# A change to a kernel

A Trainium2 kernel in Tile. Each change is traced through the code before it is run; then its result is given, and at the end why.

## The inputs

From the reference program:

~~~python
D_MODEL = 1024
BATCH = 1
SEQ = 1024
DEPTH = 1
DEC_BATCH = 8
DEC_SEQ = 4
PAST_LEN = 4096
PAGE_SIZE = 128
ATTN_WIDTH = D_MODEL // 2
HEAD_DIM = 64
N_HEADS = ATTN_WIDTH // HEAD_DIM
N_KV_HEADS = 2
GROUP = N_HEADS // N_KV_HEADS
KV_WIDTH = N_KV_HEADS * HEAD_DIM
WINDOW = 128
POOL_WIDTH = D_MODEL - ATTN_WIDTH
POOL_WINDOWS = (2, 4, 8, 16)
N_POOL_GROUPS = len(POOL_WINDOWS)
POOL_GROUP_WIDTH = POOL_WIDTH // N_POOL_GROUPS
POOL_STATE = max(POOL_WINDOWS) - 1
IN_WIDTH = ATTN_WIDTH + 2 * KV_WIDTH + POOL_WIDTH
MIX_WIDTH = ATTN_WIDTH + POOL_WIDTH
D_FF = ((8 * D_MODEL + 3 * 256 - 1) // (3 * 256)) * 256
PLE_DIM = 256
EPS = 1e-6
kernel_name = "hymba_pool_swa_sink_decoder_step"
_drawn_inputs = setup_inputs
def setup_inputs(seed: int = 0) -> dict:
    key = jax.random.key(seed)
    ks = jax.random.split(key, 24)
    f32 = jnp.float32
    def nrm(k, shape, scale):
        return jax.random.normal(k, shape, f32) * scale
    def gain(k, shape):
        return 1.0 + 0.1 * jax.random.normal(k, shape, f32)
    return {
        "x_prompt": nrm(ks[0], (BATCH, SEQ, D_MODEL), 1.0),
        "x_sample": nrm(ks[1], (DEC_BATCH, DEC_SEQ, D_MODEL), 1.0),
        "p_prompt": nrm(ks[2], (DEPTH, BATCH, SEQ, PLE_DIM), 1.0),
        "p_sample": nrm(ks[3], (DEPTH, DEC_BATCH, DEC_SEQ, PLE_DIM), 1.0),
        "cache_k": nrm(ks[4], (DEPTH, DEC_BATCH, WINDOW, N_KV_HEADS, HEAD_DIM), 1.0),
        "cache_v": nrm(ks[5], (DEPTH, DEC_BATCH, WINDOW, N_KV_HEADS, HEAD_DIM), 1.0),
        "state_pool": nrm(ks[6], (DEPTH, DEC_BATCH, POOL_STATE, POOL_WIDTH), 1.0),
        "norm_mix_pre": gain(ks[7], (DEPTH, D_MODEL)),
        "norm_mix_post": gain(ks[8], (DEPTH, D_MODEL)),
        "norm_ffn_pre": gain(ks[9], (DEPTH, D_MODEL)),
        "norm_ffn_post": gain(ks[10], (DEPTH, D_MODEL)),
        "w_in": nrm(ks[11], (DEPTH, D_MODEL, IN_WIDTH), D_MODEL ** -0.5),
        "w_out": nrm(ks[12], (DEPTH, MIX_WIDTH, D_MODEL), MIX_WIDTH ** -0.5),
        "attn_sinks": nrm(ks[13], (DEPTH, N_HEADS), 0.5),
        "w_pool": nrm(ks[14], (DEPTH, N_POOL_GROUPS, POOL_GROUP_WIDTH, POOL_GROUP_WIDTH), POOL_GROUP_WIDTH ** -0.5),
        "pool_scale": gain(ks[15], (DEPTH, POOL_WIDTH)),
        "w_gate": nrm(ks[16], (DEPTH, D_MODEL, D_FF), D_MODEL ** -0.5),
        "w_up": nrm(ks[17], (DEPTH, D_MODEL, D_FF), D_MODEL ** -0.5),
        "w_down": nrm(ks[18], (DEPTH, D_FF, D_MODEL), D_FF ** -0.5),
        "w_ple": nrm(ks[19], (DEPTH, PLE_DIM, D_MODEL), PLE_DIM ** -0.5),
        "w_ple_gate": nrm(ks[20], (DEPTH, D_MODEL, D_MODEL), D_MODEL ** -0.5),
    }
def setup_inputs(seed=0):
    import zlib
    import numpy as np
    out = dict(_drawn_inputs(seed))
    spreads = {}
    factors = {'attn_sinks': 8.0}
    for name, (base, spread) in spreads.items():
        noise = np.random.default_rng([zlib.crc32(name.encode()), seed]).standard_normal(out[name].shape)
        drawn = base * np.exp(spread * noise) if base else spread * noise
        out[name] = __import__('jax').numpy.asarray(drawn.astype(out[name].dtype))
    for name, factor in factors.items():
        out[name] = (out[name] * factor).astype(out[name].dtype)
    return out
~~~

## The kernel

This version passes the check below. Parts that the changes do not touch are left out, as marked.

~~~python
from contextlib import ExitStack
import numpy as np
import concourse.bass as bass
import concourse.tile as tile
from concourse import mybir
from concourse._compat import with_exitstack
from concourse.masks import make_identity
F32 = mybir.dt.float32
F32R = mybir.dt.float32r
AF = mybir.ActivationFunctionType
ALU = mybir.AluOpType
AX = mybir.AxisListType
P = 128
D = 1024
KC = D // P
SEQ = 1024
NDEC, DSEQ = 8, 4
T = SEQ + NDEC * DSEQ
G = 3
N = T // G
NS = (N,) * G
OFF = tuple(N * g for g in range(G + 1))
NX = N
TB = 3
WIN = 128
NB = SEQ // WIN
PW = (2, 4, 8, 16)
PST = 15
FFC = 22
SLAB = 4
NSLAB = FFC // SLAB
REST = FFC - SLAB * NSLAB
AHEAD = 3
LOOK = 4
PLE = 256
EPS = 1e-6
NEG = -1.0e30
UPRE = 16
UEXT = PST + DSEQ
ULEN = UPRE + SEQ + NDEC * UEXT
W_PAIRS = 4
W_RAW = 3
WARM = 8
A_SLOTS = 30
# ... lines 45 to 77 left out
):
    nc = tc.nc
    te, ve, se, ge = nc.tensor, nc.vector, nc.scalar, nc.gpsimd
    cpool = ctx.enter_context(tc.tile_pool(name="cpool", bufs=1))
    wpool = ctx.enter_context(tc.tile_pool(name="wpool", bufs=1))
    apool = ctx.enter_context(tc.tile_pool(name="apool", bufs=1))
    spool = ctx.enter_context(tc.tile_pool(name="spool", bufs=2))
    psum = ctx.enter_context(tc.tile_pool(name="psum", bufs=8, space=bass.MemoryType.PSUM))
    dpool = ctx.enter_context(tc.tile_pool(name="dpool", bufs=1, space=bass.MemoryType.DRAM))
    cnt = [0]
    def nm(s):
        cnt[0] += 1
        return f"{s}{cnt[0]}"
    def act_tile(shape, dt=F32, s="a"):
        return apool.tile(shape, dt, tag="a", bufs=A_SLOTS, name=nm(s))
    def half(g, dt=F32, s="h"):
        return act_tile([P, 4, NS[g]], dt, s)
    pinned = [False]
    def mt(out, src):
        ins = te.transpose(out, src, ident)
        if pinned[0]:
            tc.keep_in_program_order(ins)
    def mm(*args, **kw):
        ins = te.matmul(*args, **kw)
        if pinned[0]:
            tc.keep_in_program_order(ins)
    def bank():
        return psum.tile([P, 512], F32, tag="b", name=nm("b"))
    def tmp(n, s="t", dt=F32):
        return spool.tile([P, n], dt, tag="tmp", bufs=6, name=nm(s), padded_shape=[P, NX])
    def const(shape, src=None, s="c", dt=F32):
        t = cpool.tile(shape, dt, name=nm(s))
        if src is not None:
            nc.scalar.dma_start(t, src)
        return t
# ... lines 113 to 118 left out
    for i in range(TB - 1):
        ge.tensor_copy(diag[:, i, :], ident)
    ge.memset(diag[:, TB - 1, :], 0.0)
    ge.tensor_copy(diag[:, TB - 1, : P - lap], ident[:, lap:])
    ones = const([P, P])
    ge.memset(ones, 1.0)
    ones_r = const([P, P], dt=F32R)
    ge.tensor_copy(ones_r, ones)
    epst = const([P, 1])
    ge.memset(epst, EPS)
    plan = []
    fixed = [False]
    def fix(ins):
        if fixed[0]:
            tc.keep_in_program_order(ins)
    def split(hi, lo, src):
        fix(se.copy(hi, src))
        fix(ve.tensor_tensor(lo, src, hi.bitcast(F32), op=ALU.subtract))
    raws, pairs = {}, {}
    def w_load(j):
        if j >= len(plan) or j in raws:
            return
        src, shape = plan[j]
        t = wpool.tile(shape, F32, tag="wr", bufs=W_RAW, name=nm("wr"))
        nc.sync.dma_start(t, src)
        raws[j] = t
    def w_tile(shape, s):
        return wpool.tile(shape, F32R, tag="wp", bufs=2 * W_PAIRS, name=nm(s))
    def w_split(j):
        if j >= len(plan) or j in pairs:
            return
        w_load(j)
        shape = plan[j][1]
        hi, lo = w_tile(shape, "wh"), w_tile(shape, "wl")
        split(hi, lo, raws[j])
        pairs[j] = (hi, lo)
    lazy = [False]
    def weights(j, ahead=W_PAIRS - 1):
        for i in range(j, j + (0 if lazy[0] else ahead) + 1):
            w_split(i)
            w_load(i + 1)
        return pairs[j]
    def add_plan(src, shape):
        plan.append((src, shape))
        return len(plan) - 1
    U0 = [add_plan(w_in[6 + c], [P, KC, P]) for c in range(4)]
    WK = add_plan(w_in[0], [P, KC, P])
    WV = add_plan(w_in[1], [P, KC, P])
    WQ = [add_plan(w_in[2 + c], [P, KC, P]) for c in range(4)]
    WOP = [add_plan(w_out_a[1, j], [P, 4, 256]) for j in range(2)]
    WOA, WO = [[], []], [[None] * 4, [None] * 4]
# ... lines 170 to 174 left out
    ITEMS = []
    def item(kind, *js):
        ITEMS.append((kind, js))
        return len(ITEMS) - 1
    def direct_item(src, shape=(P, KC, P)):
        return item("direct", add_plan(src, list(shape)))
    def half_item(src):
        return item("half", add_plan(src, [P, KC, P]))
    def small_item(src):
        return item("small", add_plan(src, [P, 2, 256]))
    def seven_items(a1, a2, small=None):
        jg = direct_item(a1)
        more = () if small is None else (small_item(small),)
        ju = half_item(a2)
        return (jg, ju, item("sums", jg, ju), *more)
    STEPS = []
    def step(kind, *args):
        STEPS.append((kind, args))
    def s_one(s, i):
        c = SLAB * s + i
        step("one", s, i, (direct_item(w_gu[c, 0]), direct_item(w_gu[c, 1])))
    def s_pair(s, i):
        c = SLAB * s + i
        step("pair", s, i, seven_items(w_gu[c, 0], w_gu[c, 1]))
    def s_dn_one(s, *ts):
        for t in ts:
            step("dn_one", s, t, direct_item(w_dn[s, t // 2, t % 2]))
    def s_dn_pair(s, j):
        step("dn_pair", s, j, seven_items(w_dn[s, j, 0], w_dn[s, j, 1]))
    def s_dn_rest(*gs):
        step("dn_rest", gs, [direct_item(w_dl[j], (P, REST, 512)) for j in range(2)])
# ... lines 206 to 210 left out
    step("spill")
    for s in range(NSLAB):
        for i in range(SLAB):
            s_pair(s, i)
            if s == 0 and i < 2:
                s_dn_one(AHEAD - 1, 2 * i, 2 * i + 1)
                if i == 1:
                    step("spill_sums")
            if s and i in (1, 2):
                s_dn_pair(s - 1, i - 1)
    s_pair(NSLAB, 0)
    s_pair(NSLAB, 1)
    step("reload")
    for j in range(2):
        s_dn_pair(NSLAB - 1, j)
    step("combine")
    for s in range(AHEAD, NSLAB):
        for i in range(SLAB):
            s_one(s, i)
# ... lines 230 to 233 left out
    for i in range(REST):
        s_one(NSLAB, i)
        s_dn_one(NSLAB - 1, 2 * i, 2 * i + 1)
    for i in range(KC // 2):
        step("ple_pair", i, seven_items(w_pg[2 * i], w_pg[2 * i + 1], w_ple[i]))
        if i == 0:
            s_dn_rest(2)
    LATE = (6, 7, *range(6))
    wp = STEPS[-1][1][1][3]
    for m in LATE:
        if m < 6 and m % 2 == 0:
            wp = small_item(w_ple[m // 2])
        step("ple_one", m, wp, direct_item(w_pg[m]))
    made = {}
    def two_in_one(shape):
        t = w_tile([P, 2, shape[1] * shape[2]], "w2")
        return tuple(t[:, h, :].rearrange("p (a b) -> p a b", a=shape[1]) for h in range(2))
    def need(k, ahead=LOOK):
        for i in range(len(made), min(k + ahead + 1, len(ITEMS))):
# ... lines 253 to 261 left out
            elif kind == "small":
# ... lines 263 to 265 left out
                made[i] = hl
            else:
                made[i] = w_sums(*(raws[ITEMS[j][1][0]] for j in js))
            for kind, js in ITEMS[i + 1 : i + 3]:
# ... lines 270 to 272 left out
    def gemm(ps, ops, start=True, stop=True):
        last = len(ops) - 1
        for i, (wh, wl, xh, xl) in enumerate(ops):
            mm(ps, wh, xh, start=start and i == 0, stop=False)
            mm(ps, wh, xl, start=False, stop=False)
            mm(ps, wl, xh, start=False, stop=stop and i == last)
    def ops8(w, xs):
        wh, wl = w
        return [
            (wh[:, k, :], wl[:, k, :], xs[k // 4][0][:, k % 4, :], xs[k // 4][1][:, k % 4, :])
            for k in range(KC)
        ]
    def rstd_steps(acc):
# ... lines 286 to 290 left out
        sd = spool.tile([P, TB], F32, tag="sd", name=nm("sd"))
        fix(se.activation(sd, sm[:, :TB], AF.Sqrt, bias=epst, scale=1.0 / D))
        fix(ve.reciprocal(sd, sd))
        hl = spool.tile([P, 2, TB], F32R, tag="hl", name=nm("hl"))
        fix(ve.tensor_copy(hl[:, 0], sd))
        fix(ve.tensor_tensor(hl[:, 1], sd, hl[:, 0].bitcast(F32), op=ALU.subtract))
        dgs = []
        dg2 = act_tile([P, 2, TB, P], F32R, "dg")
        for h in range(2):
# ... lines 300 to 305 left out
            dgs.append(dg.rearrange("p i k -> p (i k)"))
        yield 6, 14
        ps = bank()
        for h in range(2):
            mm(ps[:, :n], ones_r, dgs[h][:, :n], start=h == 0, stop=h == 1)
        return ps[:, :n]
    def acc_rows():
        t = act_tile([P, 4, NX], s="acc")
        return [t[:, g, : NS[g]] for g in range(G)]
    def sum_halves(sqs, acc, eng=ve):
        a, b = sqs
        fix(eng.tensor_tensor(a, a, b, op=ALU.add))
        fix(eng.tensor_tensor(a[:, 0:2, :], a[:, 0:2, :], a[:, 2:4, :], op=ALU.add))
        fix(eng.tensor_tensor(acc, a[:, 0, :], a[:, 1, :], op=ALU.add))
    def bc4(r):
        return r.unsqueeze(1).to_broadcast([P, 4, r.shape[1]])
    def load(dst, src):
        tc.keep_in_program_order(nc.sync.dma_start(dst, src))
# ... lines 324 to 328 left out
    def x_load(g, h, n=1):
        xr[g, h] = half(g, s="xr")
        for c in range(0, 4, 4 // n):
            cs = slice(c, c + 4 // n)
            k = slice(4 * h + c, 4 * h + c + 4 // n)
            load(xr[g, h][:, cs, :], x[:, k, OFF[g] : OFF[g + 1]])
    xs, acc1, r1 = [[None] * 2 for _ in range(G)], acc_rows(), [None] * G
    def x_operand(g, h):
        t = xr[g, h]
        hi, lo = half(g, F32R), half(g, F32R)
        for c in range(4):
            gc = gn[:, 0, 4 * h + c : 4 * h + c + 1]
            fix(se.activation(hi[:, c, :], t[:, c, :], AF.Identity, scale=gc))
            fix(
                ve.scalar_tensor_tensor(
                    lo[:, c, :], t[:, c, :], gc, hi[:, c, :].bitcast(F32), op0=ALU.mult, op1=ALU.subtract
                )
            )
        xs[g][h] = hi, lo
    def x_squares(g):
        for h in range(2):
            fix(se.activation(xr[g, h], xr[g, h], AF.Square))
    def x_sums(g):
        sum_halves([xr[g, h] for h in range(2)], acc1[g])
    def u_load(c, h):
        j = U0[c]
        if h == 0:
            shape = plan[j][1]
            raws[j] = act_tile(shape) if c == 3 else wpool.tile(shape, F32, tag="wr", bufs=W_RAW, name=nm("wr"))
        load(raws[j][:, 4 * h : 4 * h + 4, :], plan[j][0][:, 4 * h : 4 * h + 4, :])
    def u_split(c, h):
        j = U0[c]
        if h == 0:
            pairs[j] = w_tile(plan[j][1], "wh"), w_tile(plan[j][1], "wl")
        split(*(t[:, 4 * h : 4 * h + 4, :] for t in pairs[j]), raws[j][:, 4 * h : 4 * h + 4, :])
# ... lines 364 to 391 left out
    for dst, src in ((psc, pscale), (skp, sink_p), (skd, sink_d)):
        load(dst, src)
    wpl = wpool.tile([P, 4, P], F32, tag="wr", bufs=W_RAW, name="wpl")
    nc.sync.dma_start(wpl, w_pool)
    mixp, mixa = [None] * G, [None] * G
    def mix_tiles(g):
        return half(g, F32R, "mh"), half(g, F32R, "ml")
# ... lines 399 to 407 left out
    def toks(a, g):
        lo, hi = UPRE + OFF[g], UPRE + min(SEQ, OFF[g + 1])
        parts = [(a[:, lo:hi], slice(0, hi - lo))]
        if hi - lo < NS[g]:
            d = a[:, UPRE + SEQ : ULEN].rearrange("p (b t) -> p b t", t=UEXT)
            parts.append((d[:, :, PST:], slice(hi - lo, NS[g])))
        return parts
    def like(a, v):
        return a.rearrange("p (b t) -> p b t", t=DSEQ) if len(v.shape) == 3 else a
    us, ups = [], {}
    for c in range(4):
        ue = act_tile([P, ULEN])
        ge.memset(ue[:, 0:UPRE], 0.0)
        us.append(ue)
    def u_decode(c):
        return us[c][:, UPRE + SEQ : ULEN].rearrange("p (b t) -> p b t", t=UEXT)
    def u_prod(c, g, h):
        if h == 0:
            ups[c, g] = bank()
        ps = ups[c, g][:, : NS[g]]
        wh, wl = pairs[U0[c]]
        xh, xl = xs[g][h]
        for k in range(4):
            mm(ps, wh[:, 4 * h + k, :], xh[:, k, :], start=h == 0 and k == 0, stop=False)
            mm(ps, wh[:, 4 * h + k, :], xl[:, k, :], start=False, stop=False)
        for k in range(4):
            mm(ps, wl[:, 4 * h + k, :], xh[:, k, :], start=False, stop=h == 1 and k == 3)
    def u_evict(c, g):
        for v, cols in toks(us[c], g):
            fix(ve.tensor_tensor(v, like(ups[c, g][:, cols], v), like(r1[g][:, cols], v), op=ALU.mult))
    def u_norm(steps, g):
        try:
            next(steps)
        except StopIteration as e:
            fix(se.copy(acc1[g], e.value))
            r1[g] = acc1[g]
# ... lines 444 to 485 left out
    def u_pool(c):
        ue, dec = us[c], u_decode(c)
        ge.tensor_copy(ppo[:, c, :], ue[:, UPRE + SEQ - PST : UPRE + SEQ])
        ge.tensor_copy(pso[:, c], dec[:, :, DSEQ:UEXT])
        s = ue
        two = [act_tile([P, ULEN]) for _ in range(min(2, c + 1))]
        for sh in range(c + 1):
            k = 1 << sh
            s2 = two[sh % 2]
            lo = 2 * k - 1
            ge.tensor_tensor(s2[:, lo:ULEN], s[:, lo:ULEN], s[:, lo - k : ULEN - k], op=ALU.add)
            s = s2
        ge.tensor_tensor(s[:, UPRE : UPRE + 16], s[:, UPRE : UPRE + 16], pfx[:, c, :], op=ALU.mult)
        for g in range(G):
            if mixp[g] is None:
                mixp[g] = mix_tiles(g)
            hi, lo = mixp[g]
            for (sv, cols), (uv, _) in zip(toks(s, g), toks(ue, g)):
                ve.scalar_tensor_tensor(sv, sv, 1.0 / PW[c], uv, op0=ALU.mult, op1=ALU.subtract)
                split(like(hi[:, c, cols], sv), like(lo[:, c, cols], sv), sv)
    def u_mix(c):
        for g in range(G):
            ps = bank()
            hi, lo = mixp[g][0][:, c, :], mixp[g][1][:, c, :]
            gemm(ps[:, : NS[g]], [(wplh[:, c, :], wpll[:, c, :], hi, lo)])
            gc = psc[:, c : c + 1]
            se.activation(hi, ps[:, : NS[g]], AF.Identity, scale=gc)
            ve.scalar_tensor_tensor(lo, ps[:, : NS[g]], gc, hi.bitcast(F32), op0=ALU.mult, op1=ALU.subtract)
    qkv = []
    def project(i, j, g):
        ps = bank()
        gemm(ps[:, : NS[g]], ops8(weights(j), xs[g]))
        ve.tensor_tensor(qkv[i][:, OFF[g] : OFF[g + 1]], ps[:, : NS[g]], r1[g], op=ALU.mult)
    PROJ = [WK, WV, *WQ]
    for i, j in enumerate(PROJ):
        qkv.append(act_tile([P, T]))
        for g in range(G) if j != WQ[-1] else (2, 0):
            project(i, j, g)
        if i < 4:
# ... lines 525 to 532 left out
    for c in range(4):
        n = NDEC * DSEQ
        ge.tensor_copy(qd[:, c * n : (c + 1) * n], qT[c][:, SEQ:])
    ys = [[half(g, s="y"), None] for g in range(G)]
    nc.scalar.dma_start(am, masks)
    nskp, nskd = const([P, 8]), const([P, 2])
    ge.tensor_scalar(nskp, skp, -1.0, None, op0=ALU.mult)
    ge.tensor_scalar(nskd, skd, -1.0, None, op0=ALU.mult)
    vtok, vmix = act_tile([P, NB, P]), act_tile([P, NB, P])
    def v_turned():
        for h in range(2):
# ... lines 544 to 548 left out
            se.copy(vtok[:, 4 * h : 4 * h + 4, :], v)
            ge.tensor_copy(vmix[0:64, 4 * h : 4 * h + 4, :], vtok[0:64, 4 * h : 4 * h + 4, :])
        ge.tensor_copy(vmix[64:P, 1:NB, :], vtok[64:P, 0 : NB - 1, :])
        ps = bank()
        mt(ps[: NDEC * DSEQ, :P], vT[:, SEQ:])
# ... lines 554 to 556 left out
    def put(o, lo_tok, n):
        v = o[:, : 4 * n].rearrange("p (c t) -> p c t", t=n)
        at = lo_tok
        while at < lo_tok + n:
# ... lines 561 to 567 left out
            se.copy(hi[:, :, dst], src)
            ve.tensor_tensor(lo[:, :, dst], src, hi[:, :, dst].bitcast(F32), op=ALU.subtract)
            at += m
    def softmax(t, nh, scale, sk, nsk):
        mx = spool.tile([P, nh], F32, tag="mx", name=nm("mx"))
        ve.tensor_reduce(mx, t, axis=AX.X, op=ALU.max)
        nmx = spool.tile([P, nh], F32, tag="nmx", name=nm("nmx"))
        ve.scalar_tensor_tensor(nmx, mx, -scale, nsk, op0=ALU.mult, op1=ALU.min)
        es = spool.tile([P, nh], F32, tag="es", name=nm("es"))
        ve.tensor_tensor(es, sk, nmx, op=ALU.add)
        se.activation(es, es, AF.Exp)
        sm = spool.tile([P, nh], F32, tag="sm", name=nm("sm"))
        for c in range(nh):
            se.activation(
                t[:, c, :], t[:, c, :], AF.Exp, bias=nmx[:, c : c + 1], scale=scale, accum_out=sm[:, c : c + 1]
            )
        ve.tensor_tensor(sm, sm, es, op=ALU.add)
        ve.reciprocal(sm, sm)
        nk = t.shape[2]
        ge.tensor_tensor(t, t, sm.unsqueeze(2).to_broadcast([P, nh, nk]), op=ALU.mult)
    def m4(i):
        return am[:, i, :].unsqueeze(1).to_broadcast([P, 4, WIN])
    def v4(a):
        return a.rearrange("p (c k) -> p c k", k=WIN)
    def scores(b):
        t = act_tile([P, 8, WIN])
        cur = [bank() for _ in range(2)]
        prv = [bank() for _ in range(2)] if b else None
        for c in range(4):
            for which, at in ((cur, b), (prv, b - 1)):
                if which is None:
                    continue
                for kv in range(2):
                    rows = slice(64 * kv, 64 * kv + 64)
                    mm(
                        which[kv][:, c * WIN : (c + 1) * WIN],
                        qT[c][rows, b * WIN : (b + 1) * WIN],
                        kT[rows, at * WIN : (at + 1) * WIN],
# ... lines 606 to 608 left out
        for kv in range(2):
            tk = t[:, 4 * kv : 4 * kv + 4, :]
            if b:
                se.copy(tk, v4(prv[kv]))
                ve.copy_predicated(tk, m4(0).bitcast(mybir.dt.int32), v4(cur[kv]))
            else:
                ve.tensor_tensor(tk, v4(cur[kv]), m4(1), op=ALU.add)
            hs = slice(4 * kv, 4 * kv + 4)
            softmax(tk, 4, 0.125, skp[:, hs], nskp[:, hs])
        return t
    def turned(b, t):
        ptc = act_tile([P, 8, WIN])
        ptp = act_tile([P, 8, WIN]) if b else None
        for kv in range(2):
            ps = bank()
            hs = slice(4 * kv, 4 * kv + 4)
            for c in range(4):
                mt(ps[:, c * P : (c + 1) * P], t[:, 4 * kv + c, :])
            fix(ve.tensor_tensor(ptc[:, hs, :], v4(ps), m4(2), op=ALU.mult))
            if b:
                fix(ve.tensor_tensor(ptp[:, hs, :], v4(ps), m4(3), op=ALU.mult))
        return ptc, ptp
# ... lines 631 to 655 left out
    NK = NDEC * WIN + NDEC * DSEQ
    def dscores():
        ts = [act_tile([P, 1, NK]) for _ in range(2)]
        for lo, n in ((0, 512), (512, 512), (1024, NDEC * DSEQ)):
            for kv in range(2):
                rows = slice(64 * kv, 64 * kv + 64)
                ps = bank()
                if lo < 1024:
                    k = ckt[rows].rearrange("p b w -> p (b w)")[:, lo : lo + n]
                else:
                    k = kT[rows, SEQ:]
                mm(ps[:, :n], qd[rows], k, start=True, stop=True)
                ve.tensor_tensor(ts[kv][:, 0, lo : lo + n], ps[:, :n], dmt[:, lo : lo + n], op=ALU.add)
        for kv in range(2):
            softmax(ts[kv], 1, 0.125, skd[:, kv : kv + 1], nskd[:, kv : kv + 1])
        return ts
    def dturned(t):
        pt = act_tile([P, NDEC + 1, P])
        for lo in (0, 4, 8):
            ps = bank()
            n = min(4, NDEC + 1 - lo)
            if lo < 8:
                for i in range(n):
                    mt(ps[:, i * P : (i + 1) * P], t[:, 0, (lo + i) * P : (lo + i + 1) * P])
                se.copy(pt[:, lo : lo + n, :], ps.rearrange("p (b c) -> p b c", c=P))
            else:
                mt(ps[: NDEC * DSEQ, :P], t[:, 0, 1024:])
                se.copy(pt[: NDEC * DSEQ, 8, :], ps[: NDEC * DSEQ, :P])
        return pt
    def dvalues(pts, o):
        sides = [slice(64 * kv, 64 * kv + 64) for kv in range(2)]
        def own(a, b):
            return a.rearrange("p (h r) -> p h r", h=4)[:, :, DSEQ * b : DSEQ * (b + 1)]
        for pt, cols in zip(pts, sides):
            mm(o[cols, :P], vdec[:, cols], pt[: NDEC * DSEQ, 8, :], start=True, stop=False)
        for b in range(NDEC):
            for pt, cols in zip(pts, sides):
                mm(own(o[cols, :P], b), cvt[:, b, cols], own(pt[:, b, :], b), start=False, stop=b == NDEC - 1)
    def out_pool(m, g):
        wh, wl = weights(WOP[m // 2], 1)
        cols = slice((m % 2) * P, (m % 2 + 1) * P)
        ps = bank()
        hi, lo = mixp[g]
        gemm(ps[:, : NS[g]], [(wh[:, k, cols], wl[:, k, cols], hi[:, k, :], lo[:, k, :]) for k in range(4)])
        se.copy(ys[g][0][:, m, :], ps[:, : NS[g]])
    acc = acc_rows()
    def squares_into(acc_g, src, first, eng=ve):
        if first:
            se.activation(acc_g, src, AF.Square)
        else:
            sq = tmp(src.shape[-1], "sq")
            se.activation(sq, src, AF.Square)
            eng.tensor_tensor(acc_g, acc_g, sq, op=ALU.add)
    def out_attn(m, g):
        wh, wl = weights(WOA[g != 2][m // 2], 1)
        cols = slice((m % 2) * P, (m % 2 + 1) * P)
        ps = bank()
        hi, lo = mixa[g]
        gemm(ps[:, : NS[g]], [(wh[:, k, cols], wl[:, k, cols], hi[:, k, :], lo[:, k, :]) for k in range(4)])
        yv = ys[g][0][:, m, :]
        ve.tensor_tensor(yv, yv, ps[:, : NS[g]], op=ALU.add)
        squares_into(acc[g], yv, m == 0)
        se.activation(yv, yv, AF.Identity, scale=gn[:, 1, m : m + 1])
    def out_proj(m, g):
        w = weights(WO[g != 2][m], int(g == 2 and m < KC - 1))
        ps = bank()
        if ys[g][1] is None:
            ys[g][1] = half(g, s="y")
        gemm(ps[:, : NS[g]], ops8(w, [mixa[g], mixp[g]]))
        se.activation(ys[g][1][:, m - 4, :], ps[:, : NS[g]], AF.Identity, scale=gn[:, 1, m : m + 1])
        squares_into(acc[g], ps[:, : NS[g]], False)
    pool = [(out_pool, m, g) for h in (0, 2) for g in (2, 0, 1) for m in (h, h + 1)]
    fill = pool[:9]
    for i in range(4):
        fill += [(out_attn, i, 2), (out_proj, 4 + i, 2)]
    fill += pool[9:]
    def filler(n):
        for _ in range(n):
            if fill:
                f, *at = fill.pop(0)
                f(*at)
    order = [6, 7, 5, 0, 1, 2, 3, 4]
    v_turned()
    td = dscores()
    t = scores(order[0])
    project(5, WQ[-1], 1)
    filler(1)
    od = bank()
    pts = [dturned(td[0])]
    filler(1)
    pts.append(dturned(td[1]))
    filler(1)
    ahead = scores(order[1])
    dvalues(pts, od)
    put(od, SEQ, NDEC * DSEQ)
    kse = act_tile([P, NDEC, WIN])
    ge.tensor_copy(kse[:, :, : WIN - DSEQ], ckt[:, :, DSEQ:])
    ge.tensor_copy(kse[:, :, WIN - DSEQ :], kT[:, SEQ:].rearrange("p (b t) -> p b t", t=DSEQ))
    nc.scalar.dma_start(ks_o, kse)
    nc.scalar.dma_start(vs_o, cvt[DSEQ:, :, :])
    nc.scalar.dma_start(vn_o, vdec)
    for a, b in zip(order, order[1:] + [None]):
        fixed[0] = lazy[0] = b is None
        t2 = ahead or (None if b is None else scores(b))
        ahead = None
        filler(1)
        parts = turned(a, t)
        if b is None:
            lazy[0] = False
            weights(WOA[1][0], 1)
        filler(1)
        values(a, parts)
        t = t2
    fixed[0] = False
    filler(len(fill))
    x1 = [[None] * 2 for _ in range(G)]
    for g in (2, 0, 1):
        for h in range(2):
            x1[g][h] = half(g, s="x1")
            nc.sync.dma_start(x1[g][h], x[:, 4 * h : 4 * h + 4, OFF[g] : OFF[g + 1]])
    x1d = [[dpool.tile([P, 4, NS[g]], F32, name=nm("x1d")) for _ in range(2)] for g in range(G)]
    fs = [None, None, []]
    now, dve = [0.0], [0.0]
    chains = []
    share = [0.6]
    def turn(n):
        now[0] += n
        for ch in [ch for ch in chains if ch[2]] or list(chains):
            while ch in chains and ch[1] <= now[0]:
                try:
                    load, wait = next(ch[0])
                except StopIteration:
                    chains.remove(ch)
                    break
                dve[0] = max(dve[0], now[0]) + load / share[0]
                ch[1] = dve[0] + wait
    def chain(steps, wait=0, alone=False):
        chains.append([steps, now[0] + wait, alone])
    def finish(ch_list):
        for ch in ch_list:
            for _ in ch[0]:
                pass
            chains.remove(ch)
    def ffn_steps(g):
        r = yield from rstd_steps(acc[g])
        for yh, xh in zip(ys[g], x1[g]):
            ve.tensor_tensor(yh, yh, bc4(r), op=ALU.mult)
            ve.tensor_tensor(xh, xh, yh, op=ALU.add)
            se.activation(yh, xh, AF.Square)
            yield 20, 0
        yield 0, 13
        sum_halves(ys[g], acc[g])
        yield 20, 6
        r = yield from rstd_steps(acc[g])
        for h in range(2):
            nc.sync.dma_start(x1d[g][h], x1[g][h])
            for c in range(4):
                k = 4 * h + c
                ve.scalar_tensor_tensor(
                    ys[g][h][:, c, :], x1[g][h][:, c, :], gn[:, 2, k : k + 1], r, op0=ALU.mult, op1=ALU.mult
                )
            yield 14, 0
            if (g, h) == (1, 0):
                t_sum("T1", f7, ys[0], ys[1], flat(ys))
                yield 20, 0
            else:
                op = f_operand(ys[g][h], g)
                yield 10, 0
                if g == 2:
                    nc.sync.dma_start(fsd[h], ys[g][h])
                    fs[2].append(op)
                else:
                    f7[f"B{h + 1}{g + 1}"] = op
        if g == 1:
            for name in ("T3", "T2", "T4"):
                t_sum(name, f7, ys[0], ys[1], flat(ys))
                yield 20, 0
    def flat(t):
        return t[0][0], t[0][1], t[1][0], t[1][1]
    def f_operand(src, g):
        hi, lo = half(g, F32R, "fh"), half(g, F32R, "fl")
        split(hi, lo, src)
        return hi, lo
    f7 = {}
    fsd = [dpool.tile([P, 4, N], F32, name=nm("fsd")) for _ in range(2)]
    def t_sum(name, b7, c0, c1, to):
        (b11, b21), (b12, b22) = c0, c1
        o11, o21, o12, o22 = to
        out, a, b = {
            "T1": (o11, b12, b11),
            "T3": (o12, b22, b12),
            "T2": (o22, b22, o11),
            "T4": (o21, b21, o22),
        }[name]
        ve.tensor_tensor(out, a, b, op=ALU.subtract)
        b7[name] = f_operand(out, 0)
    pinned[0] = True
    chain(ffn_steps(2), 8, alone=True)
    for m in range(4):
        for g in (0, 1):
            out_attn(m, g)
            turn(12)
    for m in range(4, KC):
        weights(WO[1][m], 0)
    for m in range(4, KC):
        out_proj(m, 0)
        turn(24)
    chain(ffn_steps(0), 19)
    for m in range(4, KC):
        out_proj(m, 1)
        need(0, m - 4)
        turn(24)
    chain(ffn_steps(1), 19)
    finish(chains[:-2])
    share[0] = 0.45
    def w_sums(a1, a2):
        a11, a12, a21, a22 = a1[:, 0:4, :], a1[:, 4:8, :], a2[:, 0:4, :], a2[:, 4:8, :]
        for out, a, b, op in (
            (a22, a21, a22, ALU.add),
            (a21, a11, a21, ALU.subtract),
            (a11, a22, a11, ALU.subtract),
            (a12, a12, a11, ALU.subtract),
        ):
            ge.tensor_tensor(out, a, b, op=op)
        two = []
        for src in (a1, a2):
            hl = w_tile([P, KC, P], "sh"), w_tile([P, KC, P], "sl")
            split(*hl, src)
            two.append(hl)
        (s24, s31) = two
        return {"S2": quarter(s24, 0), "S4": quarter(s24, 1), "S3": quarter(s31, 0), "S1": quarter(s31, 1)}
    def ops4(w, x):
        return [(w[0][:, k, :], w[1][:, k, :], x[0][:, k, :], x[1][:, k, :]) for k in range(4)]
    def quarter(w, h):
        return tuple(t[:, 4 * h : 4 * h + 4, :] for t in w)
    def product(w, x):
        ps = bank()
        gemm(ps[:, :N], ops4(w, x))
        turn(12)
        return ps[:, :N]
    def direct(w, xs2):
        ps = bank()
        gemm(ps[:, :N], ops8(w, xs2))
        turn(24)
        return ps[:, :N]
    def add(out, a, ps):
        ve.tensor_tensor(out, a, ps, op=ALU.add)
    def seven(items, x7, done):
        ig, iu, is_ = items[:3]
        wg = need(ig)
        p1 = tmp(N, "p1")
        se.copy(p1, product(quarter(wg, 0), x7["B11"]))
        c11 = tmp(N, "c11")
        add(c11, p1, product(quarter(wg, 1), x7["B21"]))
        done("C11", c11)
        p4 = product(need(iu), x7["T4"])
        s = need(is_)
        add(p1, p1, product(s["S2"], x7["T2"]))
        u3 = tmp(N, "u3")
        add(u3, p1, product(s["S3"], x7["T3"]))
        c21 = tmp(N, "c21")
        add(c21, u3, p4)
        done("C21", c21)
        p5 = product(s["S1"], x7["T1"])
        add(u3, u3, p5)
        add(p1, p1, p5)
        done("C22", u3)
        add(p1, p1, product(s["S4"], x7["B22"]))
        done("C12", p1)
    hid = {}
    hidf = {}
    h7 = {}
    os_ = [None] * G
    def hid_put(g, s, i, ht):
        if (g, s) not in hid:
            if s < NSLAB:
                hid[g, s] = half(g, F32R, "hid"), half(g, F32R, "hid")
            else:
                t = half(g, F32R, "hid")
                hid[g, s] = t[:, :REST, :], t[:, REST : 2 * REST, :]
        hi, lo = hid[g, s]
        split(hi[:, i, :], lo[:, i, :], ht)
    def h_operand(name, src):
        t = act_tile([P, 2, 2, N], F32R, "hp")
        split(t[:, 0], t[:, 1], src)
        h7[name] = t[:, 0], t[:, 1]
    def h_sum(name, out, a, b):
        ve.tensor_tensor(out, a, b, op=ALU.subtract)
        h_operand(name, out)
    def h_operands():
        b11, b21, b12, b22 = (hidf[g][:, 2 * k : 2 * k + 2, :] for g in (0, 1) for k in range(2))
        h_operand("B11", b11)
        h_operand("B21", b21)
        h_operand("B22", b22)
        h_sum("T1", b11, b12, b11)
        h_sum("T3", b12, b22, b12)
        h_sum("T2", b22, b22, b11)
        h_sum("T4", b21, b21, b22)
    def do_pair(s, i, items):
        t = {}
        def done(which, c):
            t[which] = c
            if which in ("C11", "C12"):
                se.activation(c, c, AF.Silu)
            if which == "C11" and i == 0 and s < NSLAB:
                for g in (0, 1):
                    hidf[g] = half(g, s="hf")
            for g, a, b in ((0, "C21", "C11"), (1, "C22", "C12")):
                if which == ("C21", "C12")[g]:
                    if s < NSLAB:
                        ve.tensor_tensor(hidf[g][:, i, :], t[a], t[b], op=ALU.mult)
                    else:
                        ve.tensor_tensor(t[a], t[a], t[b], op=ALU.mult)
                        hid_put(g, s, i, t[a])
        seven(items, f7, done)
        if s < NSLAB and i == SLAB - 1:
            h_operands()
    def do_one(s, i, items):
        if (s, i) == (AHEAD, 0):
            do_reload_sums()
        sl = tmp(N, "sl")
        se.activation(sl, direct(need(items[0]), fs[2]), AF.Silu)
        ve.tensor_tensor(sl, sl, direct(need(items[1]), fs[2]), op=ALU.mult)
        hid_put(2, s, i, sl)
    def o_add(g, m, ps):
        if os_[g] is None:
            os_[g] = [half(g, s="o") for h in range(2)]
        o = os_[g][m // 4][:, m % 4, :]
        if (g, m) not in begun:
            begun.add((g, m))
            se.copy(o, ps)
        else:
            ve.tensor_tensor(o, o, ps, op=ALU.add)
        return o
    begun = set()
    def do_dn_one(s, t, it):
        wh, wl = need(it)
        hi, lo = hid[2, s]
        for r in range(2):
            ps = bank()
            gemm(ps[:, :N], [(wh[:, 2 * c + r, :], wl[:, 2 * c + r, :], hi[:, c, :], lo[:, c, :]) for c in range(SLAB)])
            turn(12)
            o_add(2, 4 * (t % 2) + 2 * (t // 2) + r, ps[:, :N])
    accp = {}
    def do_dn_pair(s, j, items):
        ia, ib, is_ = items
        for at, which, h, x in (
            (1, ia, 0, "B11"),
            (2, ia, 1, "B21"),
            (4, ib, None, "T4"),
            (6, is_, "S2", "T2"),
            (7, is_, "S3", "T3"),
            (5, is_, "S1", "T1"),
            (3, is_, "S4", "B22"),
        ):
            w = need(which)
            w = w if h is None else w[h] if which == is_ else quarter(w, h)
            xh, xl = h7[x]
            if at not in accp:
                accp[at] = half(0, s="ap")
            for r in range(2):
                ps = bank()
                gemm(ps[:, :N], [(w[0][:, 2 * c + r, :], w[1][:, 2 * c + r, :], xh[:, c, :], xl[:, c, :]) for c in range(2)])
                turn(6)
                o = accp[at][:, 2 * j + r, :]
                if s:
                    ve.tensor_tensor(o, o, ps[:, :N], op=ALU.add)
                else:
                    se.copy(o, ps[:, :N])
    def do_combine():
        for a, b in ((2, 1), (1, 6), (7, 1), (1, 5), (1, 3), (4, 7), (7, 5)):
            ve.tensor_tensor(accp[a], accp[a], accp[b], op=ALU.add)
        os_[0] = [accp[2], accp[4]]
        os_[1] = [accp[1], accp[7]]
        for g in (0, 1):
            begun.update((g, m) for m in range(KC))
    osd = [dpool.tile([P, 4, N], F32, name=nm("osd")) for _ in range(2)]
    def do_spill():
        finish(list(chains))
    def do_spill_sums():
        for d, t in zip(osd, os_[2]):
            nc.sync.dma_start(d, t)
    def do_reload():
        for h in range(2):
            t = half(2, s="fr")
            nc.sync.dma_start(t, fsd[h])
            fs[2][h] = f_operand(t, 2)
    def do_reload_sums():
        os_[2] = [half(2, s="o") for _ in range(2)]
        for d, t in zip(osd, os_[2]):
            nc.sync.dma_start(t, d)
    x2 = [[None] * 2 for _ in range(G)]
    x2s = [None] * G
    x27 = {}
    pls = [None] * G
    x2d = [[dpool.tile([P, 4, NS[g]], F32, name=nm("x2d")) for _ in range(2)] for g in range(2)]
    acc3 = []
    def do_dn_rest(gs, its):
        if not acc3:
            acc3.extend(acc_rows())
        for g in gs:
            hi, lo = hid[g, NSLAB]
            for m in range(KC):
                wh, wl = need(its[m // 4], 1)
                cols = slice((m % 4) * P, (m % 4 + 1) * P)
                ps = bank()
                gemm(ps[:, :N], [(wh[:, c, cols], wl[:, c, cols], hi[:, c, :], lo[:, c, :]) for c in range(REST)])
                turn(6)
                squares_into(acc3[g], o_add(g, m, ps[:, :N]), m == 0)
        if 2 in gs:
            chain(one_steps(), 40)
        else:
            share[0] = 0.5
            chain(pair_steps(), 19)
    def x2_steps(g, operand):
        for h in range(2):
            x2[g][h] = half(g, s="x2")
            nc.sync.dma_start(x2[g][h], x1d[g][h])
        r = yield from rstd_steps(acc3[g])
        for h in range(2):
            yh, xh = os_[g][h], x2[g][h]
            ve.tensor_tensor(yh, yh, bc4(r), op=ALU.mult)
            for c in range(4):
                k = 4 * h + c
                ve.scalar_tensor_tensor(
                    xh[:, c, :], yh[:, c, :], gn[:, 3, k : k + 1], xh[:, c, :], op0=ALU.mult, op1=ALU.add
                )
                if c % 2:
                    yield 12, 0
            operand(g, h, xh)
            yield 10, 0
    def pl_load(g):
        pl = half(g, F32R, "pl")
        pls[g] = pl[:, 0:2, :], pl[:, 2:4, :]
        raw = act_tile([P, 2, NS[g]])
        nc.sync.dma_start(raw, p[:, :, OFF[g] : OFF[g + 1]])
        split(*pls[g], raw)
    def pair_operand(g, h, xh):
        nc.sync.dma_start(x2d[g][h], xh)
        if (g, h) != (1, 0):
            x27[f"B{h + 1}{g + 1}"] = f_operand(xh, g)
    def pair_steps():
        for g in (0, 1):
            pl_load(g)
        for g in (0, 1):
            yield from x2_steps(g, pair_operand)
        for name in ("T1", "T2", "T4", "T3"):
            t_sum(name, x27, x2[0], x2[1], flat(os_))
            yield 15, 10
    def one_steps():
        x2s[2] = []
        yield from x2_steps(2, lambda g, h, xh: x2s[2].append(f_operand(xh, g)))
        pl_load(2)
        yield 6, 0
    def embed(wp, xm, m, g, sg):
        wh, wl = need(wp)
        ph, pl = pls[g]
        cols = slice((m % 2) * P, (m % 2 + 1) * P)
        pp = bank()
        gemm(pp[:, :N], [(wh[:, k, cols], wl[:, k, cols], ph[:, k, :], pl[:, k, :]) for k in range(2)])
        turn(6)
        ve.tensor_tensor(sg, sg, pp[:, :N], op=ALU.mult)
        yo = tmp(N, "yo")
        ve.tensor_tensor(yo, sg, xm, op=ALU.add)
        nc.sync.dma_start(y_o[:, m, OFF[g] : OFF[g + 1]], yo)
    xm = [None] * 2
    def do_ple_pair(i, items):
        if i % 2 == 0:
            for g in (0, 1):
                xm[g] = half(g, s="xm")
                nc.sync.dma_start(xm[g], x2d[g][i // 2])
        def done(which, c):
            r, g = (int(a) - 1 for a in which[1:])
            m = 2 * i + r
            se.activation(c, c, AF.Sigmoid)
            embed(items[3], xm[g][:, m % 4, :], m, g, c)
        seven(items, x27, done)
    def do_ple_one(m, wp, w):
        if m == LATE[0]:
            finish(list(chains))
        sg = tmp(N, "sg")
        se.activation(sg, direct(need(w), x2s[2]), AF.Sigmoid)
        embed(wp, x2[2][m // 4][:, m % 4, :], m, 2, sg)
    do = {
        "one": do_one,
        "pair": do_pair,
        "dn_one": do_dn_one,
        "dn_pair": do_dn_pair,
        "dn_rest": do_dn_rest,
        "combine": do_combine,
        "spill": do_spill,
        "spill_sums": do_spill_sums,
        "reload": do_reload,
        "ple_pair": do_ple_pair,
        "ple_one": do_ple_one,
    }
    for kind, args in STEPS:
        if kind == "ple_pair" and args[0] == 0:
            finish(list(chains))
            share[0] = 0.5
        do[kind](*args)
_OUTS = [
    ("y", (P, KC, T)),
    ("kp", (P, WIN)),
    ("vp", (P, P)),
    ("pp", (P, 4, PST)),
    ("ks", (P, NDEC, WIN)),
    ("vs", (WIN - DSEQ, NDEC, P)),
    ("vn", (NDEC * DSEQ, P)),
    ("ps", (P, 4, NDEC, PST)),
]
def _layout(i):
    f = lambda a: np.asarray(a, dtype=np.float32) if not isinstance(a, np.ndarray) else a
    i = {k: f(v) for k, v in i.items()}
    tok = lambda a, s, c: np.concatenate([a.reshape(-1, c), s.reshape(-1, c)]).reshape(T, c // P, P).transpose(2, 1, 0)
    heads = np.concatenate([np.r_[64 * c : 64 * c + 64, 64 * (4 + c) : 64 * (4 + c) + 64] for c in range(4)])
    w_in = i["w_in"][0]
    w_in = w_in[:, np.r_[512:768, heads, 768:1280]]
    w_out = i["w_out"][0][np.r_[heads, 512:1024]]
    tiles = lambda w: w.reshape(w.shape[0] // P, P, w.shape[1] // P, P).transpose(2, 1, 0, 3)
    wd = i["w_down"][0]
    gains = np.stack([i[n][0].reshape(KC, P).T for n in ("norm_mix_pre", "norm_mix_post", "norm_ffn_pre", "norm_ffn_post")], 1)
    sinks = i["attn_sinks"][0]
    q, c = np.arange(WIN)[:, None], np.arange(WIN)[None, :]
    masks = np.stack([1.0 * (c <= q), np.where(c <= q, 0.0, NEG), 1.0 * ((q <= c) | ((q >= 64) & (c < 64))), 1.0 * (q > c)], 1)
    r = np.arange(P)[:, None]
    rb, rj = (r % 32) // DSEQ, r % DSEQ
    kb, kw = np.arange(NDEC * WIN)[None, :] // WIN, np.arange(NDEC * WIN)[None, :] % WIN
    nb, nj = np.arange(NDEC * DSEQ)[None, :] // DSEQ, np.arange(NDEC * DSEQ)[None, :] % DSEQ
    dmask = np.concatenate([(rb == kb) & (kw > rj), (rb == nb) & (nj <= rj)], 1)
    pfix = np.stack([np.maximum(w / (np.arange(16) + 1.0), 1.0) for w in PW])
    out = {
        "x": tok(i["x_prompt"], i["x_sample"], D),
        "p": tok(i["p_prompt"], i["p_sample"], PLE),
        "w_in": tiles(w_in),
        "w_out_a": w_out[:, :512].reshape(2, 4, P, 2, 256).transpose(0, 3, 2, 1, 4),
        "w_out_b": tiles(w_out[:, 512:]),
        "w_pool": i["w_pool"][0].transpose(1, 0, 2),
        "w_gu": np.stack([tiles(i["w_gate"][0]), tiles(i["w_up"][0])], 1),
        "w_dn": wd[: SLAB * NSLAB * P].reshape(NSLAB, SLAB, P, 2, 2, 2, P).transpose(0, 4, 3, 2, 1, 5, 6).reshape(NSLAB, 2, 2, P, KC, P),
        "w_dl": wd[SLAB * NSLAB * P :].reshape(REST, P, 2, 512).transpose(2, 1, 0, 3),
        "w_pg": tiles(i["w_ple_gate"][0]),
        "w_ple": i["w_ple"][0].reshape(2, P, 4, 256).transpose(2, 1, 0, 3),
        "gains": gains,
        "pscale": i["pool_scale"][0].reshape(4, P).T,
        "sink_p": np.broadcast_to(sinks, (P, 8)),
        "sink_d": np.repeat(sinks.reshape(2, 4).T, 32, axis=0),
        "masks": masks.astype(np.float32),
        "dmask": np.where(dmask, 0.0, NEG).astype(np.float32),
        "pfix": np.broadcast_to(pfix, (P, 4, 16)).astype(np.float32),
        "ck": i["cache_k"][0].reshape(NDEC, WIN, P).transpose(2, 0, 1),
        "cv": i["cache_v"][0].reshape(NDEC, WIN, P).transpose(1, 0, 2),
        "st": i["state_pool"][0].reshape(NDEC, PST, 4, P).transpose(3, 2, 0, 1),
    }
    return {k: np.ascontiguousarray(v) for k, v in out.items()}
def kernel(**inputs):
    import concourse.bacc as _bacc
    from concourse.bass_utils import run_bass_kernel_spmd as _run
    nc = _bacc.Bacc("TRN2", target_bir_lowering=False, num_devices=1, dynamic_dma_scratch_size=1024)
    arrays, args = {}, []
    for name, a in _layout(inputs).items():
        arrays[f"in_{name}_dram"] = a
        args.append(nc.dram_tensor(f"in_{name}_dram", a.shape, mybir.dt.from_np(a.dtype), kind="ExternalInput").ap())
    for name, shape in _OUTS:
        args.append(nc.dram_tensor(f"out_{name}_dram", shape, F32, kind="ExternalOutput").ap())
    with tile.TileContext(nc) as tc:
        trunk_kernel(tc, *args)
    r = _run(nc, [arrays], core_ids=[0])
    o = {name: np.asarray(r.results[0][f"out_{name}_dram"]) for name, _ in _OUTS}
# ... lines 1225 to 1237 left out
~~~

## The check

Each version is built for the chip and then run in the instruction-level simulator with its race detector on. The run must end, and the outputs must be finite and agree with the reference within bounds. A version can fail by a data race, a semaphore race, a deadlock, NaN or inf, wrong values, a read of memory that it has not written, or a refusal by the build. The simulator fills memory that was never written with NaN and refuses most reads of bytes that still belong to an earlier tile. Tile gives a tile its slot at its first write; tiles of one tag take their slots in the order in which the code first writes them, while other ready work may be reordered; a deadlock over slots is found when the kernel is built.

## Change 1, to the kernel above

~~~diff
--- before.py
+++ after.py
@@ -870,20 +870,18 @@
     share[0] = 0.45
     def w_sums(a1, a2):
         a11, a12, a21, a22 = a1[:, 0:4, :], a1[:, 4:8, :], a2[:, 0:4, :], a2[:, 4:8, :]
-        for out, a, b, op in (
-            (a22, a21, a22, ALU.add),
-            (a21, a11, a21, ALU.subtract),
-            (a11, a22, a11, ALU.subtract),
-            (a12, a12, a11, ALU.subtract),
+        two = []
+        for src, steps in (
+            (a2, ((a21, a11, a21, ALU.subtract), (a22, a22, a21, ALU.subtract))),
+            (a1, ((a11, a11, a22, ALU.add), (a12, a12, a22, ALU.subtract))),
         ):
-            ge.tensor_tensor(out, a, b, op=op)
-        two = []
-        for src in (a1, a2):
+            for out, a, b, op in steps:
+                ge.tensor_tensor(out, a, b, op=op)
             hl = w_tile([P, KC, P], "sh"), w_tile([P, KC, P], "sl")
             split(*hl, src)
             two.append(hl)
-        (s24, s31) = two
-        return {"S2": quarter(s24, 0), "S4": quarter(s24, 1), "S3": quarter(s31, 0), "S1": quarter(s31, 1)}
+        s32, s14 = two
+        return {"S2": quarter(s32, 1), "S4": quarter(s14, 1), "S3": quarter(s32, 0), "S1": quarter(s14, 0)}
     def ops4(w, x):
         return [(w[0][:, k, :], w[1][:, k, :], x[0][:, k, :], x[1][:, k, :]) for k in range(4)]
     def quarter(w, h):
@@ -944,13 +942,17 @@
         h_operand(name, out)
     def h_operands():
         b11, b21, b12, b22 = (hidf[g][:, 2 * k : 2 * k + 2, :] for g in (0, 1) for k in range(2))
-        h_operand("B11", b11)
-        h_operand("B21", b21)
-        h_operand("B22", b22)
-        h_sum("T1", b11, b12, b11)
-        h_sum("T3", b12, b22, b12)
-        h_sum("T2", b22, b22, b11)
-        h_sum("T4", b21, b21, b22)
+        for name, b in (("B11", b11), ("B21", b21), ("B22", b22)):
+            h_operand(name, b)
+            yield 6, 0
+        for name, *args in (
+            ("T1", b11, b12, b11),
+            ("T3", b12, b22, b12),
+            ("T2", b22, b22, b11),
+            ("T4", b21, b21, b22),
+        ):
+            h_sum(name, *args)
+            yield 11, 0
     def do_pair(s, i, items):
         t = {}
         def done(which, c):
@@ -969,7 +971,7 @@
                         hid_put(g, s, i, t[a])
         seven(items, f7, done)
         if s < NSLAB and i == SLAB - 1:
-            h_operands()
+            chain(h_operands(), 6)
     def do_one(s, i, items):
         if (s, i) == (AHEAD, 0):
             do_reload_sums()
@@ -998,6 +1000,8 @@
             o_add(2, 4 * (t % 2) + 2 * (t // 2) + r, ps[:, :N])
     accp = {}
     def do_dn_pair(s, j, items):
+        if j == 0:
+            finish(list(chains))
         ia, ib, is_ = items
         for at, which, h, x in (
             (1, ia, 0, "B11"),
~~~

### Trace

1. The diff, hunk by hunk.
- Hunk 1, `w_sums`: new order and formulas for the four GpSimd ops on quarters of `a1`, `a2` (tag "wr"). `a2` is split before `a1`'s ops. The "wp" tiles `sh`, `sl` and the S1..S4 mapping are reassigned.
- Hunk 2, `h_operands`: becomes a generator with the same seven `hp` tiles (tag "a") and the same in-place sums on `hidf`.
- Hunk 3, `do_pair`: `chain(h_operands(), 6)` defers those instructions into later `turn` calls.
- Hunk 4, `do_dn_pair`: `finish(list(chains))` when `j == 0`.

2. Old `w_sums`, capitals for the original values. a22 = A21+A22 = S1. a21 = A11−A21 = S3. a11 = S1−A11 = S2. a12 = A12−S2 = S4.

3. New `w_sums`. Do the same four values come out?
- `(a21, a11, a21, subtract)`: a21 = A11−A21 = S3.
- `(a22, a22, a21, subtract)`: a22 = A22−A11+A21 = S2.
- The split of `a2` gives `s32`, quarter 0 = S3 and quarter 1 = S2. The dict has `"S2": quarter(s32, 1)` and `"S3": quarter(s32, 0)`.
- `(a11, a11, a22, add)`: a11 = A11+S2 = A21+A22 = S1.
- `(a12, a12, a22, subtract)`: a12 = A12−S2 = S4. `split` only reads `a2`, so a22 still holds S2.
- `s14` has quarter 0 = S1 and quarter 1 = S4, as returned.

The values match. S1 takes two more fp32 roundings, about 1e-7 relative. All operands are F32 SBUF tiles, legal for GpSimd, and each op reads and writes the same partitions. Four "wp" tiles are still taken, of equal shape. The earlier splits of the originals read the same tiles, so the tile dependencies order them before the overwrite. The lines of `need` that make them are left out.

4. Is `h7` written before it is read? Its only reader is `xh, xl = h7[x]` in `do_dn_pair`. The step order is pair(s,3), pair(s+1,0), pair(s+1,1), dn_pair(s,0), pair(s+1,2), dn_pair(s,1). For s=4 it is pair(5,0), pair(5,1), reload, dn_pair(4,0), dn_pair(4,1). At `j == 0`, `finish` drains every chain first. The next chain starts after pair(s+1,3), which is later than dn_pair(s,1). So `h7` holds slab s for both j, and the stale-name suspicion ends at `finish(list(chains))`.

5. Does the generator read the right `hidf`? Its first line, `b11, b21, b12, b22 = (hidf[g][...] ...)`, runs at the first `next`, not at `chain`. `hidf[g] = half(g, s="hf")` rebinds in `done` when `which == "C11" and i == 0 and s < NSLAB`, that is inside pair(s+1,0). The question is which comes first.
- Let t0 be `now[0]` at `chain`. The entry is `[steps, t0 + 6, False]`.
- Pair(s+1,0) enters `seven`. `product(quarter(wg, 0), x7["B11"])` calls `turn(12)`, so now = t0+12.
- `ch[1] = t0+6 <= t0+12`, so `next` runs and unpacks all four slices from the old `hidf`.
- `done("C11", c11)` comes only after the second `product`.
- An `alone` chain would block it, but `step("spill")` ran `finish(list(chains))` before pair(0,0).

The binding is taken one product before the rebind. For s=4, pair(5,0) has `s < NSLAB` false and never rebinds.

6. When do the chain's steps land? `share[0]` is 0.45, so load 6 costs 13.3 and load 11 costs 24.4. Assume `dve[0] <= now`, and count from t0. Turns in pair(s+1,0) fall at 12, 24, …, 84.
- 12: B11, next due 25.3.
- 36: B21, due 49.3.
- 60: B22, due 73.3.
- 84: T1, due 108.4.
- Pair(s+1,1) turns at 96 to 168. 120: T3, due 144.4. 156: T2, due 180.4.
- T4 is emitted by `finish`.

At s=0, `dn_one` belongs after pair(0,0) and pair(0,1), before this chain exists. A larger `dve[0]` only delays steps after the first. The generator keeps the order B11, B21, B22, T1, T3, T2, T4, so `h_operand("B11", b11)` reads b11 before T1 overwrites it, and T4 reads b22 after it holds T2. The new `hidf` tiles written by pair(s+1,i) are different tiles from those being summed.

7. Slots of tag "a", `A_SLOTS = 30`. Does the deferral raise the live count until Tile deadlocks? Old code, during pairs and `dn_pair` for s ≥ 1:
- `f7`: the names read are B11, B21, B22, T1..T4, two tiles each, 14.
- `accp`: 7.
- `hidf`: 2.
- `h7`: 7.
- Total 30, equal to the constant, so there is no spare slot.
- `os_[2]`, `fs[2]` and `x1` are spilled to DRAM. `hid[2, 2]` is last read by the `dn_one` steps in slab 0.

In the old code `h_operands` needs old `hidf` 2 plus `h7` 7, which also gives 30.

8. New code, s ≥ 1. After pair(s,3) the live tiles are `f7` 14, `accp` 7 and old `hidf` 2, so 23, the previous `h7` having been released by dn_pair(s−1,1). The first writes in program order:
- 12: B11, 24. 36: B21, 25.
- New `hidf[0]` at `done("C21")`, after the fifth product at 60. B22 comes at 60, 26, then `hidf[0]`, 27.
- 84: T1, 28. New `hidf[1]` at `done("C12")`, 29.
- 120: T3, 30.

Old `hidf[0]` holds b11 and b21. It is read by T2 (`b22 − b11`) and by T4 and its split. Old `hidf[1]` holds b12 and b22, and T4 reads b22.

9. T2's step: `h_sum` writes b22 in place, then `h_operand` first-writes a new `hp` tile, the 31st. Which live tile could be released first?
- Old `hidf[0]` and old `hidf[1]` wait for T4. T4's subtract needs only T2's subtract, so it can run early. After it, old `hidf[1]` still waits for the T2 split, which needs the slot. Old `hidf[0]` waits for the T4 split, whose `hp` tile is first written after T2's.
- The `h7` tiles wait for `dn_pair`, and only part of that can run. B11 is read in dn_pair(s,0) and again in dn_pair(s,1). `pinned[0]` is True, so the matmuls keep program order. In dn_pair(s,0) the product at=6 reads T2 and stalls before j=1 is reached.
- `f7`, `accp` and the new `hidf` live on into later steps.

Nothing can be released, so the T2 tile waits for ever.

10. Check of the count at s=0. `accp` is first written inside dn_pair(0,0), after `finish`, so the live count is 14+2+2+7 = 25, which fits. The jam first arises for s=1, with a peak need of 14+7+2+2 plus six `hp` tiles = 31. A different timing in step 6 changes nothing, because both new `hidf` tiles are written in pair(s+1,0), while T2 cannot come before the fifth later turn plus its loads, past 84. B12 in `f7` is never made, since `(g, h) == (1, 0)` takes the T1 branch, which confirms 14.

11. Weighing. The `w_sums` algebra, the `h7` names and the `hidf` binding all close. The slot cycle of step 9 holds on every schedule and is found when the kernel is built, before any value is computed. The forecast is a deadlock over tag "a" at the T2 operand of slab 1.

Verdict before the run: it deadlocks (chance of passing: 7 in 100).

### Result

The version deadlocked.

~~~text
DeadlockException: Deadlock detected!
Tile hp967_5990 (needed by I-5991, InstTensorCopy from kernel.py::135) is waiting for a slot of tag 'a' of pool 'apool' (bufs=30); all of that tag's slots are held by ap830_5196, ap833_5213, ap841_5244, ap846_5265, ap849_5282, ap852_5299, ap855_5316, fh597_3724, fh603_3761, fh626_3914, fh633_3951, fh644_4024, fh655_4094, fh665_4165, fl598_3725, fl604_3762, fl627_3915, fl634_3952, fl645_4025, fl656_4095, fl666_4166, hf786_4943, hf787_4944, hf928_5767, hf929_5768, hp925_5747, hp936_5796, hp942_5831, hp946_5867, hp959_5937.
Tile wr980_6064 (needed by I-6065, InstDMACopy from kernel.py::143) is waiting for a slot of tag 'wr' of pool 'wpool' (bufs=3); all of that tag's slots are held by wr948_5876, wr957_5921, wr971_6018.
Tile sh976_6054 (needed by I-6056, InstTensorCopy from kernel.py::135) is waiting for a slot of tag 'wp' of pool 'wpool' (bufs=8); all of that tag's slots are held by sh953_5911, sh955_5917, sl954_5912, sl956_5918, w2947_5873, w2970_6015, wh960_5940, wl961_5941.
If the tiles on a line above must be live at the same time, raise bufs= for their tag or give some of them another tag.
  line 1225, in kernel: with tile.TileContext(nc) as tc:
~~~

## Trying a fix

Step 9 found it: hp967 is slab 1's T2 operand, and the 30 holders are 7 `ap`, 14 `fh`/`fl`, old hf786/hf787, new hf928/hf929 and 5 `hp`. A repair must write all seven `hp` tiles before the next pair's first new half, at "C21".

~~~diff
--- before.py
+++ after.py
@@ -960,4 +960,6 @@
             if which in ("C11", "C12"):
                 se.activation(c, c, AF.Silu)
+            if which == "C21" and i == 0:
+                finish(list(chains))
             if which == "C11" and i == 0 and s < NSLAB:
                 for g in (0, 1):
~~~

At "C21" of each pair with i == 0 the remaining operands are emitted before the first write of a new `hidf` or `hid` tile. The peak is 14 + 7 + 2 + 7 = 30, and the new halves take the slots of the old two, which nothing then holds. The first two products still precede most of the chain, so deferral remains. The `wr` and `wp` waits look like consequences; a cycle of theirs in the left-out lines of `need` is the main remaining risk. Chance of passing: 88 in 100.

The patched version passed the check.

The patched version passed, though it was not run on a chip. The patch cures the slot cycle. It gives up the deferral of T1 to T4 into later `turn` calls; pair(5,0) was not shown to need it. "must write all seven `hp` tiles" is too strong: by count, `finish` before "C12" would serve. "which nothing then holds" is false: old `hidf[1]` is held until T4's subtract has run, and old `hidf[0]` until T4's split has run.

## Why change 1 failed

A tile gets its slot at its first write, and tiles of one tag are first written in code order. These facts of Tile's slot allocation decide the case, with `A_SLOTS = 30`. Before the change, the immediate call `h_operands()` placed every read of the old `hidf` pair ahead of the new pair's first write, so the old pair could always be freed. After it, both new halves are first written before T2's operand tile. That tile needs a thirty-first slot, while old `hidf[1]` waits for T2's split and old `hidf[0]` for T4's. The "wr" and "wp" lines are likely consequences.

On a chip. The build stops while the instructions are being ordered, so no program exists and nothing reaches a chip.

The trace in hindsight. Steps 8 and 9 decided it. One detail of step 9 is false: the pinned matmuls of dn_pair(s,0) stall already at the product at=4, which reads T4, whose tile is first written after T2's, so at=6 is not reached. The cycle is the same. Step 6 rested on the guess `dve[0] <= now`; step 10 removed that dependence, since loads of 13.3 × 3 + 24.4 × 2 put T2 past 84. Step 3 relied on the left-out lines of `need`. The patched version keeps the new `w_sums` and passed, which agrees with step 3.

To carry over. When work that frees tiles is deferred into a generator or chain, list the first writes of that tag in the new code order and count the live tiles against `bufs`. Where the count passes `bufs`, ask whether some holder can be released without the write that waits. Do so especially where the old peak already equals the slot count.
